# A change to a kernel

A Trainium2 kernel in Tile. Each change is traced through the code before it is run; then its result is given, and at the end why.

## The inputs

From the reference program:

~~~python
D_MODEL = 1024
BATCH = 1
SEQ = 256
DEPTH = 2
CHUNK = 64
Q_BLOCK = 128
EPS = 1e-6
A_HEADS = 8
A_NOPE = 64
A_ROPE = 32
A_VDIM = 64
A_QLORA = 256
A_KVLORA = 128
ROPE_THETA = 10000.0
B_HEADS = 4
B_DIM = 64
POOL_WINDOWS = (2, 4, 8, 16)
POOL_CH = 64
A_WIDTH = A_HEADS * A_VDIM
B_WIDTH = B_HEADS * B_DIM
C_WIDTH = len(POOL_WINDOWS) * POOL_CH
D_MIX = A_WIDTH + B_WIDTH + C_WIDTH
A_IN = A_QLORA + A_KVLORA + A_ROPE
B_IN = 3 * B_WIDTH
D_IN = A_IN + B_IN + C_WIDTH
N_GROUPS = 4
EXPERTS_PER_GROUP = 8
TOP_K_INNER = 2
D_EXPERT = 256
kernel_name = 'hybrid_mla_stickbreak_pool_hmoe'
_drawn_inputs = setup_inputs
def setup_inputs(seed: int = 0) -> dict:
    key = jax.random.key(seed)
    ks = jax.random.split(key, 20)
    L, D = DEPTH, D_MODEL
    def nrm(k, shape, fan_in):
        return jax.random.normal(k, shape, jnp.float32) * (fan_in ** -0.5)
    def gain(k, shape):
        return 1.0 + 0.02 * jax.random.normal(k, shape, jnp.float32)
    return {
        'x': jax.random.normal(ks[0], (BATCH, SEQ, D), jnp.float32),
        'norm1_g': gain(ks[1], (L, D)),
        'w_in': nrm(ks[2], (L, D, D_IN), D),
        'q_norm_g': gain(ks[3], (L, A_QLORA)),
        'w_uq': nrm(ks[4], (L, A_QLORA, A_HEADS * (A_NOPE + A_ROPE)), A_QLORA),
        'kv_norm_g': gain(ks[5], (L, A_KVLORA)),
        'w_ukv': nrm(ks[6], (L, A_KVLORA, A_HEADS * (A_NOPE + A_VDIM)), A_KVLORA),
        'pool_w': nrm(ks[7], (L, len(POOL_WINDOWS), POOL_CH, POOL_CH), POOL_CH),
        'pool_scale': gain(ks[8], (L, C_WIDTH)),
        'w_out': nrm(ks[9], (L, D_MIX, D), D_MIX),
        'norm2_g': gain(ks[10], (L, D)),
        'w_group': nrm(ks[11], (L, D, N_GROUPS), D),
        'b_group': 0.01 * jax.random.normal(ks[12], (L, N_GROUPS), jnp.float32),
        'w_expert': nrm(ks[13], (L, D, N_GROUPS * EXPERTS_PER_GROUP), D),
        'b_expert': 0.01 * jax.random.normal(ks[14], (L, N_GROUPS * EXPERTS_PER_GROUP), jnp.float32),
        'w_gate': nrm(ks[15], (L, N_GROUPS, EXPERTS_PER_GROUP, D, D_EXPERT), D),
        'w_up': nrm(ks[16], (L, N_GROUPS, EXPERTS_PER_GROUP, D, D_EXPERT), D),
        'w_down': nrm(ks[17], (L, N_GROUPS, EXPERTS_PER_GROUP, D_EXPERT, D), D_EXPERT),
        'final_g': gain(ks[18], (D,)),
    }
def setup_inputs(seed=0):
    import zlib
    import numpy as np
    out = dict(_drawn_inputs(seed))
    spreads = {}
    factors = {'q_norm_g': 8.0, 'kv_norm_g': 2.823, 'b_group': 3.026, 'final_g': 8.481, 'b_expert': 3.218}
    for name, (base, spread) in spreads.items():
        noise = np.random.default_rng([zlib.crc32(name.encode()), seed]).standard_normal(out[name].shape)
        drawn = base * np.exp(spread * noise) if base else spread * noise
        out[name] = __import__('jax').numpy.asarray(drawn.astype(out[name].dtype))
    for name, factor in factors.items():
        out[name] = (out[name] * factor).astype(out[name].dtype)
    return out
~~~

## The kernel

This version passes the check below. Parts that the changes do not touch are left out, as marked.

~~~python
from collections import deque
from contextlib import ExitStack
import numpy as np
import concourse.bass as bass
import concourse.tile as tile
from concourse import mybir
F32 = mybir.dt.float32
F32R = mybir.dt.float32r
I32 = mybir.dt.int32
U32 = mybir.dt.uint32
AF = mybir.ActivationFunctionType
OP = mybir.AluOpType
AX = mybir.AxisListType
L, S, D = 2, 256, 1024
NH, NE, CAP = 8, 32, 32
WIN = (2, 4, 8, 16)
EPS = 1e-6
BIG = 1e30
NSLOT = 23
AHEAD = 3
NV = 61
TAIL = 4
SM_UK, SM_UV, SM_PW, SM_RT = 0, 512, 1024, 1280
class Null:
    def __getattr__(self, name):
        return self
    def __call__(self, *args, **kwargs):
        return self
    __getitem__ = __call__
class Ring:
    def __init__(self, nc, pool, plan):
        self.nc, self.pool, self.plan = nc, pool, plan
        self.idle = deque(range(NSLOT))
        self.stream, self.issued, self.now = [], 0, 0
        self.live, self.first, self.spans = {}, {}, {}
    def tile(self, dtype):
        i = self.idle.popleft()
        return i, self.pool.tile([128, 2048], dtype, name=f"slot{i}", tag=f"slot{i}")
    def tick(self):
        self.now += 1
        while self.plan and self.issued < len(self.stream) and self.plan[self.issued] <= self.now:
            name, src, then = self.stream[self.issued]
            self.live[name] = i, t = self.tile(F32)
# ... lines 44 to 54 left out
    def take(self, name, dtype=F32):
        if self.plan:
            self.live[name] = self.tile(dtype)
        self.tick()
        self.first[name] = self.now
        return self.live[name][1] if self.plan else self.pool
    def get(self, name):
        self.tick()
        self.first.setdefault(name, self.now)
        return self.live[name][1] if self.plan else self.pool
    def drop(self, *names):
        for n in names:
            if self.plan:
                self.idle.append(self.live.pop(n)[0])
            self.spans.setdefault(n, []).append((self.first.pop(n), self.now + 1))
        self.tick()
    def rehearsed(self):
        used = np.zeros(self.now + 3, int)
        for v in self.spans.values():
            for a, b in v:
                used[a:b] += 1
# ... lines 76 to 84 left out
def v3(t, a, b, c0=0):
    return t[:, c0:c0 + a * b].rearrange("p (a b) -> p a b", a=a)
class Net:
    def __init__(self, tc, ctx, a, plan):
# ... lines 89 to 91 left out
        big = into(tc.tile_pool(name="big", bufs=1))
        cst = into(tc.tile_pool(name="cst", bufs=1))
        self.sm = into(tc.tile_pool(name="sm", bufs=2))
        psp = into(tc.tile_pool(name="ps", bufs=1, space=bass.MemoryType.PSUM))
        into(tc.manual_schedule())
        self.ps = psp.tile([128, 8, 512], F32, name="ps")
        self.x = big.tile([128, 2, D], F32, name="x")
        self.ss, self.xq = None, {}
        self.ring = r = Ring(nc, big, plan)
        self.feed, self.ready = deque(), deque()
        def load_x(q):
            return lambda: nc.sync.dma_start(self.x[:, :, q * 256:q * 256 + 256], a["x"][q])
        def add(name, src, *then):
            r.stream.append((name, src, then))
        def w(l, k, *idx, then=()):
            for i in idx:
                add(f"{k}{i}.{l}", a[k][l, i], *then)
        def we(l, g, *idx):
            for i in idx:
                add(f"we{g * 12 + i}.{l}", a["we"][(l * 8 + g) * 12 + i])
# ... lines 112 to 135 left out
        c = lambda n, *s, dt=F32: cst.tile([128, *s], dt, name=n)
# ... lines 137 to 150 left out
        g.affine_select(self.lower, self.ones, pattern=[[1, 128]], compare_op=OP.is_gt, fill=0.0,
                        base=0, channel_multiplier=-1)
        nc.vector.tensor_scalar(self.nones, self.ones, -1.0, None, op0=OP.mult)
        nc.vector.tensor_scalar(self.ntri, self.lower, 1.0, None, op0=OP.subtract)
        g.memset(self.tq[0:64, 0], -(96.0 ** -0.5))
# ... lines 156 to 167 left out
    def tables(self):
        q, a = self.nc.sync, self.a
        q.dma_start(self.tk, a["tk"])
        q.dma_start(self.tq[64:128, 0], a["tq"])
        q.dma_start(self.tq[0:64, 1], a["tq"])
        q.dma_start(self.band, a["band"])
    def mm(self, out, lhsT, rhs, start, stop):
        self.nc.tensor.matmul(out, lhsT, rhs, start=start, stop=stop, skip_group_check=True)
    def warm(self, n, bank):
        for _ in range(n):
            self.mm(self.ps[:, bank, 0:128], self.ones, self.ident, True, True)
    def mm3(self, out, a, b, start, stop):
        self.mm(out, a[0], b[0], start, False)
        self.mm(out, a[0], b[1], False, False)
        self.mm(out, a[1], b[0], False, stop)
    def parts(self, hi, lo, in_, scale=None, pool=False):
        V = self.nc.gpsimd if pool else self.nc.vector
        self.ev("v" if pool else "a", hi, in_, scale)
        if scale is None:
            V.tensor_tensor(lo, in_, hi.bitcast(F32), op=OP.subtract)
        else:
            V.scalar_tensor_tensor(lo, in_, scale, hi.bitcast(F32), op0=OP.mult, op1=OP.subtract)
    def weights(self, l):
        add = lambda name, c, n, last, how=0: self.feed.append((f"{name}.{l}", c, n, last, how))
# ... lines 192 to 201 left out
        for c in (6, 7, 4, 5, 0, 1, 2, 3):
            for n in range(2):
                add(f"wo{c // 2}", c % 2 * 1024 + n * 512, 512, c % 2 + n == 2)
        self.wbuf = [v3(self.ring.take(n, F32R), 4, 512) for n in ("wH", "wL")]
        self.turns = 0
    def split(self, ahead=AHEAD):
        while self.feed and len(self.ready) <= ahead:
            name, c, n, last, how = self.feed.popleft()
            piece = self.ring.get(name)[:, c:c + n]
            hl = [b[:, self.turns % 4, 0:n] for b in self.wbuf]
            self.parts(*hl, piece, pool=self.turns % 2 and not how)
            self.turns += 1
            self.ready.append(hl)
            if last:
                self.ring.drop(name)
    def weight(self, ahead=AHEAD):
        self.split(ahead)
        return self.ready.popleft()
    def tr(self, out, in_):
        self.nc.tensor.transpose(out, in_, self.ident)
    def ev(self, eng, out, in_, scale=None):
        nc = self.nc
        if eng == "a":
            nc.scalar.activation(out, in_, AF.Copy, scale=1.0 if scale is None else scale)
        elif scale is None:
            nc.vector.tensor_copy(out, in_)
        else:
            nc.vector.tensor_scalar(out, in_, scale, None, op0=OP.mult)
    def square(self, eng, junk, in_, acc):
        if eng == "a":
            self.nc.scalar.activation(junk, in_, AF.Square, accum_out=acc)
        else:
            self.nc.vector.scalar_tensor_tensor(junk, in_, 1.0, in_, op0=OP.mult, op1=OP.mult, accum_out=acc)
    def squares(self, q, junk, engines="aa"):
        if q == 0:
            self.ss = self.sm.tile([128, 2, 4], F32, name="ss")
        for t in range(2):
            self.square(engines[t], junk[:, t * 256:t * 256 + 256], self.x[:, t, q * 256:q * 256 + 256],
                        self.ss[:, t, q:q + 1])
    def inv_rms(self, name):
        nc = self.nc
        s = self.sm.tile([128, 2], F32, name="s")
        r = self.sm.tile([128, 2], F32, name=name)
        nc.vector.tensor_reduce(s, self.ss, axis=AX.X, op=OP.add)
        nc.vector.tensor_scalar(s, s, 1.0 / D, EPS, op0=OP.mult, op1=OP.add)
        nc.gpsimd.tensor_tensor(r, s, self.half[:, 0:2], op=OP.pow)
        return r
    def arrive(self, l, q):
        if q == 0:
            self.xp = [v3(self.ring.take(n, F32R), 8, 256) for n in ("xH", "xL")]
            self.cw = self.ring.take("cw")
            self.weights(l)
        xH, xL = self.xp
        b = self.ps[:, 3]
        for t in range(2):
            for i in range(2):
                k = 2 * q + i
                self.tr(b[:, i * 256 + t * 128:i * 256 + t * 128 + 128], self.x[:, t, k * 128:k * 128 + 128])
        for i in range(2):
            k = 2 * q + i
            self.parts(xH[:, k], xL[:, k], b[:, i * 256:i * 256 + 256], self.vec[:, l, k:k + 1])
            if k == 0:
                self.split(0)
    def measure(self, l, q):
        self.squares(q, self.cw, "av")
        if q == 3:
            self.r1 = self.inv_rms("r1")
    def scales(self):
        V, r1 = self.nc.vector, self.r1
        self.rb2 = r1[:, :, None].to_broadcast([128, 2, 2])
        self.rr = self.sm.tile([128, 2, 2], F32, name="rr")
        V.tensor_tensor(self.rr, self.rb2, self.rb2, op=OP.mult)
        V.tensor_tensor(self.rr, self.rr, self.widths[:, None, :].to_broadcast([128, 2, 2]), op=OP.mult)
    def project_in(self, l, q, part):
        ps, w, k = self.ps, self.weight(AHEAD - (q == 1 and part == 3)), 2 * q + part % 2
        if part < 2:
            for i, j in ((0, 0), (0, 1), (1, 0)):
                for t in range(2):
                    self.mm(ps[:, 4 + t, 0:416], self.xp[i][:, k, t * 128:t * 128 + 128], w[j], k + i + j == 0,
                            k == 7 and i == 1)
        else:
            for b in range(4):
                self.mm3(ps[:, b // 2, b % 2 * 256:b % 2 * 256 + 256], [p[:, b * 128:b * 128 + 128] for p in w],
                         [x[:, k] for x in self.xp], k == 0 and b % 2 == 0, k == 7)
        if q == 3:
            (self.scales, self.latents, self.rescale, self.heads)[part]()
    def latents(self):
        V, G, ps = self.nc.vector, self.nc.gpsimd, self.ps
        sq, self.s2 = (self.sm.tile([128, 2, 2], F32, name=n) for n in ("sq", "s2"))
        for t in range(2):
            for j, c in enumerate((slice(0, 256), slice(256, 384))):
                self.square("a", self.cw[:, 512 + t * 256:768 + t * 256][:, 0:c.stop - c.start], ps[:, 4 + t, c],
                            sq[:, t, j:j + 1])
        V.tensor_tensor(sq, sq, self.rr, op=OP.mult)
        V.tensor_scalar(sq, sq, EPS, None, op0=OP.add)
        G.tensor_tensor(self.s2, sq, self.half.rearrange("p (a b) -> p a b", a=2), op=OP.pow)
        self.dg, self.tkr = v3(self.cw, 2, 128, 1024), v3(self.cw, 2, 64, 1664)
        for t in range(2):
            V.tensor_scalar(self.dg[:, t], self.ident, self.r1[:, t:t + 1], None, op0=OP.mult)
        V.tensor_tensor(self.tkr, self.tk, self.r1[:, :, None].to_broadcast([128, 2, 64]), op=OP.mult)
    def rescale(self):
        V, ps, cw, s2 = self.nc.vector, self.ps, self.cw, self.s2
        V.tensor_tensor(s2, s2, self.rb2, op=OP.mult)
        for t in range(2):
            self.mm(ps[:, 3, t * 128:t * 128 + 128], self.ones, self.dg[:, t], True, True)
        self.bw = self.ring.take("bw")
        rb = self.rb = v3(self.bw, 2, 256)
        for j, f in enumerate((0.125, 1.0)):
            self.nc.scalar.activation(rb[:, j], ps[:, 3, 0:256], AF.Copy, scale=f)
        self.cn, self.krot = v3(cw, 2, 384), v3(cw, 2, 128, 768)
        kt, p = v3(cw, 2, 64, 1792), ps[:, 4:6]
        for t in range(2):
            for j, c in enumerate((slice(0, 256), slice(256, 384))):
                self.ev("va"[t], self.cn[:, t, c], p[:, t, c], s2[:, t, j:j + 1])
        for o, i, n in ((0, 384, 32), (32, 400, 16), (48, 384, 16)):
            V.tensor_tensor(kt[:, :, o:o + n], p[:, :, i:i + n], self.tkr[:, :, o:o + n], op=OP.mult)
        V.tensor_tensor(self.krot.rearrange("p t (a b) -> p t a b", a=4),
                        kt[:, :, None, 0:32].to_broadcast([128, 2, 4, 32]),
                        kt[:, :, None, 32:64].to_broadcast([128, 2, 4, 32]), op=OP.add)
    def heads(self):
        self.qk = v3(self.bw, 4, 256, 512)
        for b in range(2):
            self.nc.vector.tensor_tensor(self.qk[:, 2 * b:2 * b + 2], v3(self.ps[:, b], 2, 256),
                                         self.rb[:, b:b + 1].to_broadcast([128, 2, 256]), op=OP.mult)
    def mixers(self, l):
        nc, ps, ring, vec = self.nc, self.ps, self.ring, self.vec
        sm, mm, mm3, ev, tr = self.sm, self.mm, self.mm3, self.ev, self.tr
        V, A, G = nc.vector, nc.scalar, nc.gpsimd
        cn, krot, qk, r1 = self.cn, self.krot, self.qk, self.r1
        vt = ring.take("vt")
        va, vu = v3(vt, 2, 512), v3(vt, 2, 512, 1024)
        def values_in(ks):
            for k in ks:
                w = self.weight()
                for t in range(2):
                    mm3(ps[:, 6 + t], [x[:, k, t * 128:t * 128 + 128] for x in self.xp], w, k == 0, k == 7)
        values_in(range(1))
        for t in range(2):
            for j in range(2):
                tr(ps[:, 4, j * 256 + t * 128:j * 256 + t * 128 + 128], cn[:, t, j * 128:j * 128 + 128])
            tr(ps[:, 5, t * 128:t * 128 + 128], cn[:, t, 256:384])
            tr(ps[:, 5, 256 + t * 128:256 + t * 128 + 128], krot[:, t])
        values_in(range(1, 2))
        zb = ps[:, 0:4]
        for j in range(2):
            for k in range(2):
                for h in (2 * j, 2 * j + 1):
                    r = slice(64 * (h % 2), 64 * (h % 2) + 64)
                    mm(zb[:, h, (0, 256)[k]:(256, 384)[k]], qk[r, 2 + j, k * 128:k * 128 + 128],
                       qk[r, j, k * 128:256], k == 0, True)
        ring.drop("cw", "bw")
        sp = v3(ring.take("sp"), 4, 384)
        def earlier(s):
            d = s.rearrange("p (b q) -> p b q", b=3)[:, 0::2]
            G.affine_select(d, d, pattern=[[0, 2], [1, 128]], compare_op=OP.is_gt, fill=0.0, base=0,
                            channel_multiplier=-1)
        cT = ring.take("cT", F32R)
        cq, ck = [v3(cT, 2, 256, i * 768) for i in range(2)], [cT[:, i * 768 + 512:i * 768 + 768] for i in range(2)]
        kT = ring.take("kT")
        kv = v3(kT, 8, 256)
        self.parts(*ck, ps[:, 5, 0:256], vec[:, l, 18:19])
        for j in range(2):
            self.parts(cq[0][:, j], cq[1][:, j], ps[:, 4, j * 256:j * 256 + 256], vec[:, l, 16 + j:17 + j])
        ev("a", kv[64:128, 0::2], ps[64:128, 5, None, 256:512].to_broadcast([64, 4, 256]))
        ev("v", kv[0:64, 1::2], ps[0:64, 5, None, 256:512].to_broadcast([64, 4, 256]))
        for h in (0, 2):
            hs = slice(h, h + 2)
            values_in((2 + h,))
            A.activation(sp[:, hs], zb[:, hs, 0:384], AF.Abs)
            values_in((3 + h,))
            A.activation(sp[:, hs], sp[:, hs], AF.Exp, scale=-1.0)
            values_in((4 + h,) if h else ())
            A.activation(sp[:, hs], sp[:, hs], AF.Ln, bias=1.0)
            for i in (h, h + 1):
                V.scalar_tensor_tensor(sp[:, i], zb[:, i, 0:384], 0.0, sp[:, i], op0=OP.max, op1=OP.add)
                earlier(sp[:, i])
        values_in((7,))
        ring.drop("xH", "xL")
        for t in range(2):
            ev("av"[t], vu[:, t], ps[:, 6 + t], r1[:, t:t + 1])
        w = self.weight()
        for j in range(2):
            b = ps[:, 4 + j]
            for e in range(2):
                c = (2 * j + e) * 128
                mm3(b[:, e * 256:e * 256 + 256], [p[:, c:c + 128] for p in w], ck, True, True)
            ev("a", kv[0:64, 4 * j:4 * j + 4:2], v3(b, 2, 256)[0:64])
            ev("v", kv[64:128, 4 * j + 1:4 * j + 4:2], v3(b, 2, 256)[64:128])
        w = self.weight()
        for t in range(2):
            mm3(ps[:, 6 + t], [p[:, t * 128:t * 128 + 128] for p in ck], w, True, True)
            ev("av"[t], va[:, t], ps[:, 6 + t])
        qT = ring.take("qT")
        qv = v3(qT, 8, 256)
        for j in range(4):
            b, w = ps[:, (4, 5, 6, 7)[j]], [p.rearrange("p (r e c) -> p r e c", r=2, e=2) for p in self.weight()]
            for e in range(2):
                for rc in range(2):
                    mm3(b[:, e * 256:e * 256 + 256], [p[:, rc, e] for p in w], [p[:, rc] for p in cq],
                        rc == 0, rc == 1)
            V.tensor_tensor(qv[:, 2 * j:2 * j + 2], v3(b, 2, 256), self.tq, op=OP.mult)
            if j == 1:
                sH, sL = (v3(ring.take(n, F32R), 4, 384) for n in ("sH", "sL"))
            if j % 2:
                hs = slice(j - 1, j + 1)
                A.activation(sH[:, hs], sp[:, hs], AF.Copy)
                G.tensor_tensor(sL[:, hs], sp[:, hs], sH[:, hs].bitcast(F32), op=OP.subtract)
        ring.drop("cT")
        pw, pt, dT = v3(ring.take("pw"), 5, 384), v3(ring.take("pt"), 2, 384), v3(ring.get("pt"), 2, 256, 768)
        low, sums = sm.tile([128, 8, 2], F32, name="low"), sm.tile([128, 8, 2], F32, name="sums")
        spans = (slice(0, 128), slice(128, 384))
        def scores(h):
            b, s = ps[:, 4 + h % 2], pw[:, h % 4]
            mm(b[:, 0:128], qv[:, h, 0:128], kv[:, h, 0:128], True, True)
            mm(b[:, 128:384], qv[:, h, 128:256], kv[:, h], True, True)
            for j, c in enumerate(spans):
                V.tensor_tensor_reduce(s[:, c], b[:, c], self.mask[:, 128 - 128 * j:256], 1.0, BIG, OP.add, OP.min,
                                       low[:, h, j:j + 1])
        def exps(h):
            s = pw[:, h % 4]
            for j, c in enumerate(spans):
                A.activation(s[:, c], s[:, c], AF.Exp, scale=-1.0, bias=low[:, h, j:j + 1],
                             accum_out=sums[:, h, j:j + 1])
        def normalise(j):
            hs = slice(2 * j, 2 * j + 2)
            V.reciprocal(sums[:, hs], sums[:, hs])
            for h in (2 * j, 2 * j + 1):
                for i, c in enumerate(spans):
                    V.tensor_scalar(pw[:, h % 4, c], pw[:, h % 4, c], sums[:, h, i:i + 1], None, op0=OP.mult)
        def turn(h):
            b = ps[:, (6, 4)[h % 2]]
            for j in range(3):
                tr(b[:, j * 128:j * 128 + 128], pw[:, h % 4, j * 128:j * 128 + 128])
            ev("av"[h % 2], pt[:, h % 2], b[:, 0:384])
        def values(o, h, v, p):
            r = slice(64 * (h % 2), 64 * (h % 2) + 64)
            c = slice(h * 64, h * 64 + 64)
            mm(o[r, 0:256], v[:, 0, c], p[:, 0:256], True, False)
            mm(o[r, 128:256], v[:, 1, c], p[:, 256:384], False, True)
        for h in range(2):
            scores(h)
            exps(h)
        def between(h):
            for p in (sH, sL):
                mm(zb[:, h, 0:384], self.ntri, p[:, h], False, False)
                mm(zb[:, h, 128:256], self.nones, p[:, h, 256:384], False, p is sL)
        for h in (0, 2):
            between(h)
            between(h + 1)
            A.activation(sp[:, h:h + 2], zb[:, h:h + 2, 0:384], AF.Exp)
            for i in (h, h + 1):
                earlier(sp[:, i])
        ring.drop("sH", "sL")
        mixed = [v3(ring.take(n, F32R), 8, 256) for n in ("mH", "mL")]
        mH, mL = mixed
        small = ring.get(f"sm.{l}")
        for wi in range(4):
            o = ps[64 * (wi % 2):64 * (wi % 2) + 64, 6, wi // 2 * 256:wi // 2 * 256 + 256]
            u0, u1 = (vu[:, t, 256 + wi * 64:320 + wi * 64] for t in range(2))
            bd = self.band[:, wi]
            mm(o[:, 0:128], u0, bd[:, 0:128], True, True)
            mm(o[:, 144:256], u1, bd[:, 16:128], True, True)
            mm(o[:, 128:144], u1, bd[:, 144:160], True, False)
            mm(o[:, 128:144], u0, bd[:, 128:144], False, True)
        ev("v", dT, v3(ps[:, 6], 2, 256))
        normalise(0)
        scores(2)
        for j in range(2):
            mm(ps[:, 7, j * 256:j * 256 + 256], small[:, SM_PW + j * 128:SM_PW + j * 128 + 128], dT[:, j], True, True)
        for j in range(2):
            self.parts(mH[:, 6 + j], mL[:, 6 + j], ps[:, 7, j * 256:j * 256 + 256], vec[:, l, 19 + j:20 + j])
        scores(3)
        turn(0)
        exps(2)
        exps(3)
        wr = v3(small, 8, 36, SM_RT)
        V.tensor_tensor(wr, wr, vec[:, l, 8:16, None].to_broadcast([128, 8, 36]), op=OP.mult)
        po = ps[:, 0:4]
        def project(c, w=None, ts=range(2), ns=range(2)):
            for n in ns:
                wn = w[n] if w else self.weight()
                for t in ts:
                    mm3(po[:, 2 * t + n], [m[:, c, t * 128:t * 128 + 128] for m in mixed], wn, c == 6, c == 3)
        project(6)
        normalise(1)
        turn(1)
        project(7)
        for h in range(4):
            values(ps[:, 7, h // 2 * 256:h // 2 * 256 + 256], h, vu, sp[:, h])
        self.parts(mH[:, 4:6], mL[:, 4:6], v3(ps[:, 7], 2, 256))
        ring.drop("sp")
        for j in range(4):
            if j < 2:
                scores(2 * j + 4)
                scores(2 * j + 5)
            for h in (2 * j, 2 * j + 1):
                values(ps[:, 7, 0:256], h, va, pt[:, h % 2])
            self.parts(mH[:, j], mL[:, j], ps[:, 7, 0:256])
            if j < 3:
                turn(2 * j + 2)
                turn(2 * j + 3)
            if j < 2:
                exps(2 * j + 4)
                exps(2 * j + 5)
            if j == 1:
                ring.drop("qT", "kT")
            project((4, 5, 0, 1)[j])
            if j < 2:
                normalise(j + 2)
        ring.drop("pw", "pt", "vt")
        return project
    def route(self, l, project):
        nc, ps, ring, vec, sm = self.nc, self.ps, self.ring, self.vec, self.sm
        V, A, G, mm = nc.vector, nc.scalar, nc.gpsimd, self.mm
        T = lambda n, *s: sm.tile([128, *s], F32, name=n, bufs=1)
        tt = V.tensor_tensor
        ws = [[self.weight() for _ in range(2)] for _ in range(2)]
        hn, xT = ring.take("hn"), ring.take("x2")
        hv, xv = v3(hn, 2, D), v3(xT, 2, D)
        wr = v3(ring.get(f"sm.{l}"), 8, 36, SM_RT)
        s4, r2, lT = T("s4", 2, 2), T("r2", 2), self.lT
        lg, g8, e8 = T("lg", 2, 40), T("g8", 2, 8), T("e8", 2, 8)
        gi, ei = (sm.tile([128, 2, 8], U32, name=n, bufs=1) for n in ("gi", "ei"))
        ne, em, h, sel = T("ne", 2, 4), T("em", 2, 32), T("h", 2, 2, 32), T("sel", 2, 32)
        comb, pos, ns = T("comb", 2, 32), T("pos", 2, 32), T("ns", 2, 32)
        st, po = {}, ps[:, 0:4]
        def land(t, n):
            c = slice(n * 512, n * 512 + 512)
            tt(self.x[:, t, c], self.x[:, t, c], po[:, 2 * t + n], op=OP.add)
        def turn(t, n):
            b = ps[:, 4 + 2 * t + n]
            for i in range(4):
                k = 4 * n + i
                self.tr(b[:, i * 128:i * 128 + 128], self.x[:, t, k * 128:k * 128 + 128])
            self.ev("av"[n], xv[:, t, n * 512:n * 512 + 512], b)
        def gauge(t, n):
            c = slice(n * 512, n * 512 + 512)
            self.square("a", hv[:, t, c], self.x[:, t, c], s4[:, t, n:n + 1])
            if n:
                s, r = s4[:, t, 0:1], r2[:, t:t + 1]
                G.tensor_tensor(s, s, s4[:, t, 1:2], op=OP.add)
                G.tensor_scalar(s, s, 1.0 / D, EPS, op0=OP.mult, op1=OP.add)
                G.tensor_tensor(r, s, self.half[:, 0:1], op=OP.pow)
        def logits(t):
            for k in range(8):
                p = k % 2
                mm(ps[64 * p:64 * p + 36, t, 0:128], wr[:, k], xv[:, t, k * 128:k * 128 + 128], k < 2, k > 5)
            self.ev("a", lT[0:36, t], ps[0:36, t, 0:128])
            self.ev("a", lT[64:100, t], ps[64:100, t, 0:128])
        def by_tokens(t):
            mm(ps[:, 2, t * 64:t * 64 + 40], lT[:, t], self.pair, True, True)
        def group(t):
            V.scalar_tensor_tensor(lg[:, t], ps[:, 2, t * 64:t * 64 + 40], r2[:, t:t + 1], vec[:, l, 21:61],
                                   op0=OP.mult, op1=OP.add)
            V.max(g8[:, t], lg[:, t, 0:8])
            V.max_index(gi[:, t], g8[:, t], lg[:, t, 0:8])
            tt(ne[:, t], self.iota[:, 0:4], gi[:, t, 0:1].to_broadcast([128, 4]), op=OP.not_equal)
        def choose(t):
            V.scalar_tensor_tensor(em[:, t].rearrange("p (g e) -> p g e", g=4),
                                   ne[:, t, :, None].to_broadcast([128, 4, 8]), -BIG,
                                   lg[:, t, 8:40].rearrange("p (g e) -> p g e", g=4), op0=OP.mult, op1=OP.add)
            V.max(e8[:, t], em[:, t])
            V.max_index(ei[:, t], e8[:, t], em[:, t])
            tt(h[:, t], self.iota[:, None, :].to_broadcast([128, 2, 32]),
               ei[:, t, 0:2, None].to_broadcast([128, 2, 32]), op=OP.is_equal)
            G.tensor_tensor(sel[:, t], h[:, t, 0], h[:, t, 1], op=OP.add)
            G.tensor_scalar(ns[:, t], sel[:, t], -1e4, 1e4, op0=OP.mult, op1=OP.add)
        def seat(t):
            for j in range(2):
                mm(ps[:, 3, t * 32:t * 32 + 32], self.lower, h[:, t, j], t + j == 0, j == 1)
            if t == 0:
                mm(ps[:, 3, 32:64], self.ones, sel[:, 0], True, False)
        def settle(t):
            tt(pos[:, t], ns[:, t], ps[:, 3, t * 32:t * 32 + 32], op=OP.add)
            self.place(0, d, t, pos)
        for c in (2, 3):
            project(c, ws[c - 2], (0,))
        land(0, 0)
        gauge(0, 0)
        project(2, ws[0], (1,))
        land(0, 1)
        gauge(0, 1)
        G.tensor_scalar(hv[:, 0], self.x[:, 0], r2[:, 0:1], None, op0=OP.mult)
        turn(0, 0)
        turn(0, 1)
        project(3, ws[1], (1,), (0,))
        land(1, 0)
        logits(0)
        gauge(1, 0)
        project(3, ws[1], (1,), (1,))
        land(1, 1)
        ring.drop("mH", "mL", "wH", "wL")
        by_tokens(0)
        turn(1, 0)
        gauge(1, 1)
        turn(1, 1)
        group(0)
        choose(0)
        logits(1)
        self.ev("a", hv[:, 1], self.x[:, 1], r2[:, 1:2])
        self.warm(2, 7)
        by_tokens(1)
        self.warm(2, 7)
        seat(0)
        self.warm(4, 7)
        d = self.sm.tile([128, 2, 128], F32, name="d")
        wk = ring.take("g0")
        group(1)
        settle(0)
        choose(1)
        self.gather(l, hv, d, wk, 4, (0,), (0,))
        seat(1)
        self.gather(l, hv, d, wk, 4, (0,), (1,))
        settle(1)
        st[0] = [d, *self.gather(l, hv, d, wk, 4, (1,))]
        ring.drop("x2", f"sm.{l}")
        bc = lambda ap, n: ap[:, :, None].to_broadcast([128, 2, n])
        dl, ex, w = T("dl", 2, 5), T("ex", 2, 5), T("w", 2, 4)
        tt(dl[:, :, 0:4], lg[:, :, 0:4], bc(g8[:, :, 0], 4), op=OP.subtract)
        tt(dl[:, :, 4], e8[:, :, 1], e8[:, :, 0], op=OP.subtract)
        A.activation(ex, dl, AF.Exp)
        nc.scalar.preload_act_table_set("silu_and_others")
        V.tensor_reduce(w[:, :, 0], ex[:, :, 0:4], axis=AX.X, op=OP.add)
        V.tensor_scalar(w[:, :, 1], ex[:, :, 4], 1.0, None, op0=OP.add)
        V.reciprocal(w[:, :, 0:2], w[:, :, 0:2])
        tt(w[:, :, 2], w[:, :, 0], w[:, :, 1], op=OP.mult)
        tt(w[:, :, 3], w[:, :, 2], ex[:, :, 4], op=OP.mult)
        for j in range(2):
            tt(h[:, :, j], h[:, :, j], bc(w[:, :, 2 + j], 32), op=OP.mult)
        tt(comb, h[:, :, 0], h[:, :, 1], op=OP.add)
        return hv, comb, pos, sel, st
    def place(self, g, d, t, pos):
        self.nc.vector.tensor_tensor(d[:, t].rearrange("p (e s) -> p e s", e=4),
                                     self.iota[:, None, :].to_broadcast([128, 4, 32]),
                                     pos[:, t, 4 * g:4 * g + 4, None].to_broadcast([128, 4, 32]), op=OP.is_equal)
    def gather(self, l, hv, d, wk, b0, ts=(0, 1), ns=(0, 1)):
        xs = v3(wk, 8, 128)
        for n in ns:
            for k in range(4 * n, 4 * n + 4):
                for t in ts:
                    self.mm(self.ps[:, b0 + n, k % 4 * 128:k % 4 * 128 + 128], hv[:, t, k * 128:k * 128 + 128],
                            d[:, t], t == 0 and (k % 4 == 0 or len(ts) > 1), t == 1)
            if 1 in ts:
                self.nc.vector.tensor_tensor(xs[:, 4 * n:4 * n + 4], v3(self.ps[:, b0 + n], 4, 128),
                                             self.vec[:, l, 8 + 4 * n:12 + 4 * n, None].to_broadcast([128, 4, 128]),
                                             op=OP.mult)
        return xs, wk[:, 1024:2048]
    def experts(self, l, routed):
        nc, ps, ring, vec, sm, mm = self.nc, self.ps, self.ring, self.vec, self.sm, self.mm
        V, A, G = nc.vector, nc.scalar, nc.gpsimd
        hv, comb, pos, sel, st = routed
        tail = {}
        def weigh(g):
            for t in range(2):
                d4 = st[g][0][:, t].rearrange("p (e s) -> p e s", e=4)
                G.tensor_tensor(d4, d4, comb[:, t, 4 * g:4 * g + 4, None].to_broadcast([128, 4, 32]), op=OP.mult)
        def collect(g):
            d = sm.tile([128, 2, 128], F32, name="d")
            for t in range(2):
                self.place(g, d, t, pos)
            st[g] = [d, *self.gather(l, hv, d, ring.take(f"g{g}"), 0)]
            weigh(g)
        def hidden(g):
            xs = st[g][1]
            for hf in range(2):
                w = [v3(ring.get(f"we{g * 12 + hf * 4 + j}.{l}"), 4, 512) for j in range(4)]
                for k in range(4):
                    for j in range(4):
                        mm(ps[32 * j:32 * j + 32, 2], xs[:, hf * 4 + k, 32 * j:32 * j + 32], w[j][:, k],
                           hf == 0 and k == 0, hf == 1 and k == 3)
                for j in range(4):
                    ring.drop(f"we{g * 12 + hf * 4 + j}.{l}")
        def bend(g, dT):
            d, h, ws = st[g][0], st[g][2][:, 0:256], sm.tile([128, 1], F32, name="ws")
            A.activation(h, ps[:, 2, 0:256], AF.Silu)
            for t in range(2):
                self.tr(ps[:, 3, 256 + t * 128:256 + t * 128 + 128], d[:, t])
            V.tensor_reduce(ws, ps[:, 3, 256:512], axis=AX.X, op=OP.add)
            V.scalar_tensor_tensor(h, h, ws, ps[:, 2, 256:512], op0=OP.mult, op1=OP.mult)
            V.tensor_scalar(dT, ps[:, 3, 256:512], 0.0, None, op0=OP.is_gt)
        def turn(g, hT):
            for c in range(2):
                self.tr(ps[:, 3, c * 128:c * 128 + 128], st[g][2][:, c * 128:c * 128 + 128])
            V.tensor_copy(hT, ps[:, 3, 0:256])
        def down(g, q, hT, out):
            w = ring.get(f"we{g * 12 + 8 + q}.{l}").rearrange("p (e c n) -> p e c n", e=4, c=2)
            for c in range(2):
                for j in range(4):
                    mm(out[32 * j:32 * j + 32], hT[:, c * 128 + 32 * j:c * 128 + 32 * j + 32], w[:, j, c],
                       c == 0, c == 1)
        def whole(g, hT, dT):
            ys = st[g][2]
            for q in range(4):
                down(g, q, hT, ps[:, 4 + q // 2, q % 2 * 256:q % 2 * 256 + 256])
                if q % 2:
                    n = q // 2
                    self.ev("av"[n], ys[:, n * 512:n * 512 + 512], ps[:, 4 + n])
            ring.drop(*(f"we{g * 12 + 8 + q}.{l}" for q in range(4)))
            for t in range(2):
                for n in range(2):
                    mm(ps[:, 6 + n], dT[:, t * 128:t * 128 + 128], ys[:, n * 512:n * 512 + 512], True, True)
                    xs = self.x[:, t, n * 512:n * 512 + 512]
                    V.tensor_tensor(xs, xs, ps[:, 6 + n], op=OP.add)
            ring.drop(f"g{g}")
        weigh(0)
        for g in range(8):
            if g == 8 - TAIL:
                th, tw = ring.take("th"), ring.take("tail", F32R)
            hidden(g)
            i = (g - 8 + TAIL) * 512
            hT, dT = (st[g][1][:, j:j + 2].rearrange("p k s -> p (k s)") for j in (0, 2)) if i < 0 else (
                th[:, i // 2:i // 2 + 256], tw[:, i // 2:i // 2 + 256])
            bend(g, dT)
            if g + 1 < 8:
                collect(g + 1)
            turn(g, hT)
            if i < 0:
                whole(g, hT, dT)
            else:
                tail[g] = hT, dT
                ring.drop(f"g{g}")
            if g == 1:
                cm, flag = sm.tile([128, 1], F32, name="cm"), sm.tile([128, 1], I32, name="flag")
# ... lines 725 to 728 left out
            if g == 3:
                self.overflow(l, hv, comb, pos, flag)
        ring.drop("hn")
        nc.scalar.preload_act_table_set("natural_log_exp_and_others")
        parts = v3(tw, 4, 256, 1024)
        for q in range(4):
            o, prev = v3(ps[:, 6], 2, 256), None
            def scatter(g, ys):
                for t in range(2):
                    for p in range(2):
                        mm(o[:, t], tail[g][1][:, t * 128:t * 128 + 128], ys[p], g == 8 - TAIL and t + p == 0,
                           g == 7 and p == 1)
            for i, g in enumerate(range(8 - TAIL, 8)):
                b = ps[:, (2, 7)[i % 2], 0:256]
                down(g, q, tail[g][0], b)
                ring.drop(f"we{g * 12 + 8 + q}.{l}")
                ys = [parts[:, i % 2 * 2 + p] for p in range(2)]
                self.parts(*ys, b)
                if prev:
                    scatter(*prev)
# ... lines 749 to 761 left out
            else:
                self.leave(q)
        ring.drop("th", "tail")
        if l + 1 < L:
            for i in range(4):
                self.project_in(l + 1, 3, i)
    def overflow(self, l, hv, comb, pos, flag):
        nc, ps, ring, mm = self.nc, self.ps, self.ring, self.mm
        V, A, we = nc.vector, nc.scalar, self.a["we"]
        names = ("ohT", "og0", "og1", "od", "om")
        hT, g0, g1, dn, om = (ring.take(n) for n in names)
        if not self.plan:
            return ring.drop(*names)
        hx, cw = v3(hT, 8, 256), v3(om, 2, 32)
        wd = dn.rearrange("p (q c n) -> p q c n", q=4, c=2)
        hd, fT, tmp = v3(om, 2, 256, 64), v3(om, 2, 256, 576), v3(om, 2, 32, 1088)
        count = nc.values_load(flag[0:1, 0:1], min_val=0, max_val=S)
        with self.tc.If(count > CAP):
            V.tensor_scalar(cw, pos, CAP - 0.5, None, op0=OP.is_ge)
            V.tensor_tensor(cw, cw, comb, op=OP.mult)
            for k in range(8):
                for t in range(2):
                    self.tr(ps[:, k % 2, t * 128:t * 128 + 128], hv[:, t, k * 128:k * 128 + 128])
                self.ev("av"[k % 2], hx[:, k], ps[:, k % 2, 0:256], self.vec[:, l, 8 + k:9 + k])
            with self.tc.For_i(0, 96, 12) as e0:
                for j in range(4):
# ... lines 788 to 793 left out
                    for t in range(2):
# ... lines 795 to 798 left out
                        V.scalar_tensor_tensor(hd[:, t], hd[:, t], cw[:, t, j:j + 1], ps[:, t, 256:512],
                                               op0=OP.mult, op1=OP.mult)
                        for c in range(2):
                            self.tr(ps[:, 3, c * 256 + t * 128:c * 256 + t * 128 + 128],
                                    hd[:, t, c * 128:c * 128 + 128])
                    V.tensor_copy(fT, v3(ps[:, 3], 2, 256))
# ... lines 805 to 812 left out
                V.tensor_copy(cw[:, :, 0:28], tmp[:, :, 0:28])
        ring.drop(*names)
    def leave(self, q):
        nc, ps = self.nc, self.ps
        if q == 0:
            self.fb, self.y = self.ring.take("fb"), v3(self.ring.take("y"), 2, D)
            fg = self.ring.get("fg")
            for n in range(2):
                self.mm(ps[:, n], self.ones[0:1, :], fg[0:1, n * 512:n * 512 + 512], True, True)
                nc.scalar.activation(self.fb[:, n * 512:n * 512 + 512], ps[:, n], AF.Copy)
        self.squares(q, self.fb[:, 1024:2048])
        for t in range(2):
            c = slice(q * 256, q * 256 + 256)
            (nc.vector, nc.gpsimd)[t].tensor_tensor(self.y[:, t, c], self.x[:, t, c], self.fb[:, c], op=OP.mult)
    def finish(self):
        nc, y = self.nc, self.y
        r = self.inv_rms("r3")
        for n in range(2):
            for t in range(2):
                c = slice(n * 512, n * 512 + 512)
                self.ev("va"[t], y[:, t, c], y[:, t, c], r[:, t:t + 1])
                (nc.sync, nc.scalar)[t].dma_start(self.a["out"][t, :, c], y[:, t, c])
        self.ring.drop("fg", "fb", "y")
def build(tc, a, plan=None):
    with ExitStack() as ctx:
# ... lines 838 to 855 left out
def layout(x, norm1_g, w_in, q_norm_g, w_uq, kv_norm_g, w_ukv, pool_w, pool_scale, w_out, norm2_g, w_group,
# ... lines 857 to 868 left out
    kv = w_ukv.reshape(L, 128, NH, 128)
    pw = np.zeros((L, 128, 2, 128), np.float32)
    for i in range(4):
        s = slice(64 * (i % 2), 64 * (i % 2) + 64)
        pw[:, s, i // 2, s] = pool_w[:, i]
    rt = np.concatenate([w_group, w_expert], -1).reshape(L, 8, 128, 36).transpose(0, 2, 1, 3)
    o["small"] = np.concatenate([kv[..., :64].reshape(L, 128, 512), kv[..., 64:].reshape(L, 128, 512),
                                 pw.reshape(L, 128, 256), rt.reshape(L, 128, 288)], -1)
    wo = w_out.reshape(L, 4, 2, 128, D).transpose(0, 1, 3, 2, 4)
    o["wo"] = wo.reshape(L, 4, 128, 2048)
# ... lines 879 to 903 left out
def kernel(**inputs):
    import concourse.bacc as bacc
    from concourse.bass_utils import run_bass_kernel_spmd
    arrays = layout(**{k: np.asarray(v) for k, v in inputs.items()})
    nc = bacc.Bacc("TRN2", target_bir_lowering=False, num_devices=1)
    a = {k: nc.dram_tensor("in_" + k, v.shape, F32, kind="ExternalInput").ap() for k, v in arrays.items()}
    a["out"] = nc.dram_tensor("out", (2, 128, D), F32, kind="ExternalOutput").ap()
    with tile.TileContext(nc) as tc:
        build(tc, a, build(Null(), Null()))
    r = run_bass_kernel_spmd(nc, [{"in_" + k: v for k, v in arrays.items()}], core_ids=[0])
    return np.asarray(r.results[0]["out"]).reshape(1, S, D)
~~~

## The check

Each version is built for the chip and then run in the instruction-level simulator with its race detector on. The run must end, and the outputs must be finite and agree with the reference within bounds. A version can fail by a data race, a semaphore race, a deadlock, NaN or inf, wrong values, a read of memory that it has not written, or a refusal by the build. The simulator fills memory that was never written with NaN and refuses most reads of bytes that still belong to an earlier tile. Tile gives a tile its slot at its first write; tiles of one tag take their slots in the order in which the code first writes them, while other ready work may be reordered; a deadlock over slots is found when the kernel is built.

## Change 1, to the kernel above

~~~diff
--- before.py
+++ after.py
@@ -350,7 +350,8 @@
                     mm(zb[:, h, (0, 256)[k]:(256, 384)[k]], qk[r, 2 + j, k * 128:k * 128 + 128],
                        qk[r, j, k * 128:256], k == 0, True)
         ring.drop("cw", "bw")
-        sp = v3(ring.take("sp"), 4, 384)
+        spare = ring.take("sp")
+        sp, dT = v3(spare, 4, 384), v3(spare, 2, 256, 1536)
         def earlier(s):
             d = s.rearrange("p (b q) -> p b q", b=3)[:, 0::2]
             G.affine_select(d, d, pattern=[[0, 2], [1, 128]], compare_op=OP.is_gt, fill=0.0, base=0,
@@ -407,18 +408,18 @@
                 A.activation(sH[:, hs], sp[:, hs], AF.Copy)
                 G.tensor_tensor(sL[:, hs], sp[:, hs], sH[:, hs].bitcast(F32), op=OP.subtract)
         ring.drop("cT")
-        pw, pt, dT = v3(ring.take("pw"), 5, 384), v3(ring.take("pt"), 2, 384), v3(ring.get("pt"), 2, 256, 768)
+        pw = v3(ring.take("pw"), 5, 384)
         low, sums = sm.tile([128, 8, 2], F32, name="low"), sm.tile([128, 8, 2], F32, name="sums")
         spans = (slice(0, 128), slice(128, 384))
         def scores(h):
-            b, s = ps[:, 4 + h % 2], pw[:, h % 4]
+            b, s = ps[:, 4 + h % 2], pw[:, h % 5]
             mm(b[:, 0:128], qv[:, h, 0:128], kv[:, h, 0:128], True, True)
             mm(b[:, 128:384], qv[:, h, 128:256], kv[:, h], True, True)
             for j, c in enumerate(spans):
                 V.tensor_tensor_reduce(s[:, c], b[:, c], self.mask[:, 128 - 128 * j:256], 1.0, BIG, OP.add, OP.min,
                                        low[:, h, j:j + 1])
         def exps(h):
-            s = pw[:, h % 4]
+            s = pw[:, h % 5]
             for j, c in enumerate(spans):
                 A.activation(s[:, c], s[:, c], AF.Exp, scale=-1.0, bias=low[:, h, j:j + 1],
                              accum_out=sums[:, h, j:j + 1])
@@ -427,12 +428,12 @@
             V.reciprocal(sums[:, hs], sums[:, hs])
             for h in (2 * j, 2 * j + 1):
                 for i, c in enumerate(spans):
-                    V.tensor_scalar(pw[:, h % 4, c], pw[:, h % 4, c], sums[:, h, i:i + 1], None, op0=OP.mult)
+                    V.tensor_scalar(pw[:, h % 5, c], pw[:, h % 5, c], sums[:, h, i:i + 1], None, op0=OP.mult)
         def turn(h):
             b = ps[:, (6, 4)[h % 2]]
             for j in range(3):
-                tr(b[:, j * 128:j * 128 + 128], pw[:, h % 4, j * 128:j * 128 + 128])
-            ev("av"[h % 2], pt[:, h % 2], b[:, 0:384])
+                tr(b[:, j * 128:j * 128 + 128], pw[:, h % 5, j * 128:j * 128 + 128])
+            ev("av"[h % 2], pw[:, h % 5], b[:, 0:384])
         def values(o, h, v, p):
             r = slice(64 * (h % 2), 64 * (h % 2) + 64)
             c = slice(h * 64, h * 64 + 64)
@@ -493,10 +494,13 @@
         for j in range(4):
             if j < 2:
                 scores(2 * j + 4)
+            for h in (2 * j, 2 * j + 1):
+                values(ps[:, 7, 0:256], h, va, pw[:, h % 5])
+            self.parts(mH[:, j], mL[:, j], ps[:, 7, 0:256])
+            if j < 2:
                 scores(2 * j + 5)
-            for h in (2 * j, 2 * j + 1):
-                values(ps[:, 7, 0:256], h, va, pt[:, h % 2])
-            self.parts(mH[:, j], mL[:, j], ps[:, 7, 0:256])
+            if j == 3:
+                ring.drop("pw", "vt")
             if j < 3:
                 turn(2 * j + 2)
                 turn(2 * j + 3)
@@ -508,7 +512,6 @@
             project((4, 5, 0, 1)[j])
             if j < 2:
                 normalise(j + 2)
-        ring.drop("pw", "pt", "vt")
         return project
     def route(self, l, project):
         nc, ps, ring, vec, sm = self.nc, self.ps, self.ring, self.vec, self.sm
@@ -516,8 +519,7 @@
         T = lambda n, *s: sm.tile([128, *s], F32, name=n, bufs=1)
         tt = V.tensor_tensor
         ws = [[self.weight() for _ in range(2)] for _ in range(2)]
-        hn, xT = ring.take("hn"), ring.take("x2")
-        hv, xv = v3(hn, 2, D), v3(xT, 2, D)
+        hv = v3(ring.take("hn"), 2, D)
         wr = v3(ring.get(f"sm.{l}"), 8, 36, SM_RT)
         s4, r2, lT = T("s4", 2, 2), T("r2", 2), self.lT
         lg, g8, e8 = T("lg", 2, 40), T("g8", 2, 8), T("e8", 2, 8)
@@ -581,6 +583,7 @@
         project(2, ws[0], (1,))
         land(0, 1)
         gauge(0, 1)
+        xv = v3(ring.take("x2"), 2, D)
         G.tensor_scalar(hv[:, 0], self.x[:, 0], r2[:, 0:1], None, op0=OP.mult)
         turn(0, 0)
         turn(0, 1)
~~~

### Trace

1. Hunks in diff order.
 - `sp` and `dT` now share the ring tile `"sp"`: columns 0:1536 and 1536:2048.
 - Ring name `"pt"` goes. `pw` keeps five 384-column rows, and `scores`, `exps`, `normalise` and `turn` index it with `h % 5` instead of `h % 4`.
 - `turn` evacuates its PSUM bank (6 or 4) back into `pw[:, h % 5]`.
 - In the closing loop, `scores(2 * j + 5)` moves behind the `values` pair and `parts`. `values` reads `pw`.
 - `ring.drop("pw", "vt")` moves from after the loop to trip j = 3, before `project(1)`.
 - In `route`, `take("x2")` moves to after `gauge(0, 1)`, and `xT` vanishes.

2. Shapes. `v3(spare, 4, 384)` takes columns 0 to 1536. `v3(spare, 2, 256, 1536)` takes 1536 to 2048, exactly the end of the `[128, 2048]` tile. `v3(pw, 5, 384)` takes 1920 of 2048 columns, so row 4 spans 1536:1920 and fits. `take("sp")` uses the default F32, as `"pt"` did, so `dT` keeps its dtype as the moving operand beside `small`.

3. Does anything write over `dT`, or drop it early? The `sp` accesses are `sp[:, hs]`, `sp[:, i]`, `sp[:, h]` and `sp[:, h:h + 2]`, all inside four rows of 384, below column 1536. `earlier` works on one such row. `dT` is written whole by `ev("v", dT, v3(ps[:, 6], 2, 256))` and read by the two matmuls into bank 7. `ring.drop("sp")` comes only after the later `values(..., vu, sp[:, h])` and its `parts`. The write comes first, the reads next, the drop last, so this closes.

4. Rows by head: h = 0..7 gives rows 0, 1, 2, 3, 4, 0, 1, 2. Before the loop, `scores`/`exps` of 0 and 1 fill rows 0 and 1, and `normalise(0)` scales them. `scores(2)` and `scores(3)` fill rows 2 and 3. `turn(0)` follows `normalise(0)`; then come `exps(2)`, `exps(3)`, `normalise(1)` (rows 2, 3) and `turn(1)`. At loop entry rows 0 and 1 hold transposed weights, rows 2 and 3 hold normalised ones, and row 4 is free.

5. Trip j = 0. `scores(4)` writes row 4. `values` reads rows 0 and 1 for heads 0 and 1. `scores(5)` then writes row 0, whose last reader, `values` of head 0, is already issued. `turn(2)` and `turn(3)` work in rows 2 and 3. `exps(4)`, `exps(5)` and `normalise(2)` work on rows 4 and 0. The move of `scores(5)` is what keeps head 0's row alive until it is consumed.

6. Trip j = 1. `scores(6)` writes row 1, last read by `values` of head 1 in trip 0. `values` reads rows 2 and 3. `scores(7)` writes row 2 after head 2's read. `turn(4)` and `turn(5)` use rows 4 and 0, after `normalise(2)` at the end of trip 0. `exps(6)` and `exps(7)` use rows 1 and 2, then `qT` and `kT` are dropped with all eight scores issued, and `normalise(3)` scales rows 1 and 2.

7. Trips j = 2 and 3. At j = 2 `values` reads rows 4 and 0, and `turn(6)`, `turn(7)` work in rows 1 and 2. At j = 3 `values` reads rows 1 and 2. No live row is ever overwritten.

8. Can the in-place evacuation write `pw[:, h % 5]` before the transposes have read it? The three `tr` calls read the row's columns 0:384 into `b`, and `ev` reads `b[:, 0:384]`, the output of all three. Its read-after-write dependency on them covers the overwrite of their input. Both ScalarE and VectorE may read PSUM and write SBUF as F32, so the operands are legal.

9. PSUM banks. `scores(4)` uses bank 4 and `scores(5)` bank 5. `turn(2)` takes bank 6 and `turn(3)` bank 4, whose earlier reader, the two `tensor_tensor_reduce` calls of `scores(4)`, is issued before it. `values` and `parts` use bank 7; the moved `scores(5)` touches only bank 5. The Trainium skill's PSUM page says different engines collide per bank and quadrant; here each pair on one bank, apart from the two reads of `parts`, which `hi` orders, is producer and consumer, or reader and later overwriter, of `self.ps`, whose overlaps Tile orders. `turn(1)`'s bank 4 against `scores(4)` is also such a pair: its VectorE copy precedes the new matmul.

10. Does crossing engines make a cycle? VectorE's reduction for `scores(5)` waits for PE's `values` of head 0 and for its own score matmuls. Those `values` wait for `ev` of `turn(0)` and `turn(1)`, issued earlier. `parts` on bank 7 precedes `scores(5)` in both streams. Every new wait points backward in program order.

11. Is `vt` or `pw` used after the new drop? At j = 3 the guards `j < 3`, `j < 2` and `j == 1` skip `turn`, `exps` and `normalise`. `project(1)` reads `mixed` and weights, neither `pw` nor `vt`. A later tile on those slots is therefore created after their last reader in code order.

12. `x2`. The first call that uses `xv` is `turn(0, 0)`, behind the new assignment; `logits` comes later still. Both closures pick up the name at call time. `land`, `gauge` and `project` before it use `self.x`, `hv` and `po` only. No `xT` remains, and the final `ring.drop("x2", ...)` matches the take.

13. Ring plan. `Null` accepts the new indexing, and the rehearsal runs the same Python, so ticks agree between both runs. One own tile fewer is live at a time (`pt`), `pw` and `vt` leave earlier, and `x2` arrives later, so compulsory occupancy of the 23 slots does not grow. Prefetches may then go earlier; the planning lines in `rehearsed` and `tick` are partly left out and not guessed at. Each prefetch takes a slot from `idle`, which only receives a slot after `drop`, and step 11 and the other drops show readers precede it.

14. Stale or missing data in `pw`: `spans` covers 0:128 and 128:384, so each row is written whole by `scores` before `exps`, `tr` and `values`. `low` and `sums` still use plain `h`, so recycled rows do not mix statistics.

15. Weighing. No fault was found. The riskiest new access is `scores(5)` and `scores(7)` overwriting rows 0 and 2; it closes on the moved line standing after `values(ps[:, 7, 0:256], h, va, pw[:, h % 5])`. The remaining doubt is the shifted prefetch plan. The forecast is that the version passes.

Verdict before the run: it passes the check (chance of passing: 91 in 100).

### Result

The version passed the check.

## Why change 1 passed

A near version produced NaN or inf:

~~~text
NonfiniteError: dt.float32@x_70_set:[[2048, 128], [1, 512]]_acted has 32768 nonfinite elements, 50%
~~~

From that version to this one:

~~~diff
--- before.py
+++ after.py
@@ -495,8 +495,9 @@
             if j < 2:
                 scores(2 * j + 4)
-                scores(2 * j + 5)
             for h in (2 * j, 2 * j + 1):
                 values(ps[:, 7, 0:256], h, va, pw[:, h % 5])
             self.parts(mH[:, j], mL[:, j], ps[:, 7, 0:256])
+            if j < 2:
+                scores(2 * j + 5)
             if j == 3:
                 ring.drop("pw", "vt")
~~~

The easiest place to break was row 0 of `pw` in trip j = 0. With five rows, `scores(5)` writes `pw[:, 5 % 5]`, which is row 0, and `turn(0)` has left head 0's transposed weights there. Their only readers are the two matmuls of `values(ps[:, 7, 0:256], h, va, pw[:, h % 5])` for h = 0. In this version `scores(5)` stands after that loop, so the read is first in program order and Tile makes the overwrite wait for it. Trip j = 1 repeats this for `scores(7)` and row 2, head 2's row.

In the near version `scores(5)` came before the `values` loop. Row 0 then held head 5's raw masked scores, and trip 1's row 2 held head 7's. Tile keeps the order as written, so no race arises: `values` multiplies `va` by untransposed, unexponentiated scores. `self.mask` is added to those scores, and with `OP.min` and `BIG` its masked entries are likely huge. The message fits large values that overflow to inf or NaN, likely after the mixer: the row of 2048 and run of 512 in its pattern fit a 512-column slice of `self.x`, such as `land` and `gauge` in `route` take. It does not name the first bad instruction. The moved line is the only difference between the two versions.

On a chip. No chip run of this version is shown, and a pass in the simulator leaves that open.

The trace in hindsight. The forecast was right. Step 5 decided it: moving `scores(5)` "is what keeps head 0's row alive until it is consumed"; step 6 does the same for `scores(7)` and row 2. The row list 0, 1, 2, 3, 4, 0, 1, 2, the 1920 columns of `pw` and the end of `dT` at 2048 all recount correctly. Step 10 is false in "`parts` on bank 7 precedes `scores(5)` in both streams": `parts` issues on ScalarE and VectorE, while the score matmuls are on PE, so the two share only VectorE's queue; no cycle follows from that. Step 12 is false in that `land`, `gauge` and `project` use "`self.x`, `hv` and `po` only": `project` also reads `mixed` and the split weights, and `gauge` uses `s4`, `r2` and `self.half`; none of them touches `xv`, so its conclusion stands. Step 13 left the slot plan open because `rehearsed` and `tick` are partly left out; the pass settles that doubt for the build and simulator.

To carry over. When a ring of rows loses its separate output buffer and a row is reused modulo a count smaller than the number of heads, list each row's last reader and check that the next writer stands after it in program order, since Tile orders whatever is written and will faithfully preserve a wrong order.
